# A change to a kernel

A Trainium2 kernel in raw Bass. Each change is traced through the code before it is run; then its result is given, and at the end why.

## The inputs

From the reference program:

~~~python
D_MODEL = 1024
BATCH = 1
SEQ = 256
DEPTH = 1
SSM_WIDTH = D_MODEL // 2
SSM_GROUP = 16
SSM_GROUPS = SSM_WIDTH // SSM_GROUP
SSM_STATE = 64
DT_MIN = 1e-3
DT_MAX = 1e-1
ATTN_HEADS = 8
HEAD_DIM = 64
ATTN_WIDTH = ATTN_HEADS * HEAD_DIM
MOBA_BLOCK = 256
MOBA_TOPK = 3
Q_CHUNK = 64
ROPE_THETA = 500000.0
ROT_DIM = HEAD_DIM // 4
IN_WIDTH = SSM_WIDTH + 3 * ATTN_WIDTH + 2 * D_MODEL
N_EXPERTS = 32
TOP_K = 4
D_FF = D_MODEL
SWIGLU_LIMIT = 7.0
SWIGLU_ALPHA = 1.702
EXPERT_ROWS = 256
RMS_EPS = 1e-5
kernel_name = 'hybrid_s5_moba_moe_block'
_drawn_inputs = setup_inputs
def setup_inputs(seed: int = 0) -> dict:
    key = jax.random.key(seed)
    ks = jax.random.split(key, 32)
    f32 = jnp.float32
    L, D, G, P, C = DEPTH, D_MODEL, SSM_GROUPS, SSM_STATE, SSM_GROUP
    def nrm(k, shape, scale):
        return jax.random.normal(k, shape, f32) * scale
    u01 = jax.random.uniform(ks[8], (L, G), f32)
    return {
        'x': nrm(ks[0], (BATCH, SEQ, D), 1.0),
        'c': nrm(ks[1], (BATCH, D), 1.0),
        'w_ada': nrm(ks[2], (L, D, 6 * D), D ** -0.5),
        'b_ada': nrm(ks[3], (L, 6 * D), 0.01),
        'g_mix': 1.0 + nrm(ks[4], (L, D), 0.01),
        'w_in': nrm(ks[5], (L, D, IN_WIDTH), D ** -0.5),
        'ssm_a_re': -0.5 + nrm(ks[6], (L, G, P), 0.01),
        'ssm_a_im': math.pi * jnp.arange(P, dtype=f32) + nrm(ks[7], (L, G, P), 0.01),
        'ssm_log_dt': math.log(DT_MIN) + u01 * (math.log(DT_MAX) - math.log(DT_MIN)),
        'ssm_b_re': nrm(ks[9], (L, G, P, C), (2 * C) ** -0.5),
        'ssm_b_im': nrm(ks[10], (L, G, P, C), (2 * C) ** -0.5),
        'ssm_c_re': nrm(ks[11], (L, G, C, P), (2 * P) ** -0.5),
        'ssm_c_im': nrm(ks[12], (L, G, C, P), (2 * P) ** -0.5),
        'ssm_d': nrm(ks[13], (L, SSM_WIDTH), 1.0),
        'w_glu': nrm(ks[14], (L, SSM_WIDTH, 2 * D), SSM_WIDTH ** -0.5),
        'w_attn_o': nrm(ks[15], (L, ATTN_WIDTH, D), ATTN_WIDTH ** -0.5),
        'w_out': nrm(ks[16], (L, D, D), D ** -0.5),
        'g_ffn': 1.0 + nrm(ks[17], (L, D), 0.01),
        'w_router': nrm(ks[18], (L, D, N_EXPERTS), D ** -0.5),
        'b_router': nrm(ks[19], (L, N_EXPERTS), 0.01),
        'w_gu': nrm(ks[20], (L, N_EXPERTS, D, 2 * D_FF), D ** -0.5),
        'b_gu': nrm(ks[21], (L, N_EXPERTS, 2 * D_FF), 0.01),
        'w_down': nrm(ks[22], (L, N_EXPERTS, D_FF, D), D_FF ** -0.5),
        'b_down': nrm(ks[23], (L, N_EXPERTS, D), 0.01),
        'g_final': 1.0 + nrm(ks[24], (D,), 0.01),
    }
def setup_inputs(seed=0):
    import zlib
    import numpy as np
    out = dict(_drawn_inputs(seed))
    spreads = {}
    factors = {'g_mix': 6.193,
     'ssm_a_re': 64.0,
     'ssm_log_dt': 20.947,
     'ssm_b_re': 22.472,
     'ssm_b_im': 32.195,
     'ssm_c_re': 25.152,
     'ssm_c_im': 22.018,
     'b_gu': 40.565,
     'b_down': 56.534,
     'g_final': 33.396,
     'ssm_a_im': 5.989,
     'g_ffn': 6.719,
     'b_router': 6.316}
    for name, (base, spread) in spreads.items():
        noise = np.random.default_rng([zlib.crc32(name.encode()), seed]).standard_normal(out[name].shape)
        drawn = base * np.exp(spread * noise) if base else spread * noise
        out[name] = jnp.asarray(drawn.astype(out[name].dtype))
    for name, factor in factors.items():
        out[name] = (out[name] * factor).astype(out[name].dtype)
    return out
~~~

## The kernel

This version passes the check below. Parts that the changes do not touch are left out, as marked.

~~~python
from contextlib import ExitStack
import numpy as np
import concourse.bass as bass
from concourse import mybir
F32 = mybir.dt.float32
I32 = mybir.dt.int32
ALU = mybir.AluOpType
ACT = mybir.ActivationFunctionType
AX = mybir.AxisListType
P = 128
D = 1024
T = 256
TT = T // P
KD = D // P
# ... lines 15 to 19 left out
EXPERTS, TOPK = 32, 4
CAP = 64
OVER = 15
ITEMS = EXPERTS + OVER
# ... lines 24 to 27 left out
LIMIT, ALPHA = 7.0, 1.702
THETA = 500000.0
HALF = HD // 8
TWO_PI = 2.0 * np.pi
ROUND = 1.5 * 2.0 ** 23
# ... lines 33 to 38 stand in the diff
    c = np.zeros((P, C_ALL), np.float32)
    p = np.arange(P)
# ... lines 41 to 64 left out
def build(nc, x, c, w_ada, b_ada, g_mix, w_in, a_re, a_im, log_dt, b_re, b_im, c_re, c_im, ssm_d,
# ... lines 66 to 68 left out
    def sb(name, shape, dt=F32):
        return ctx.enter_context(nc.sbuf_tensor(name, shape, dt))
    def sem(name):
        return ctx.enter_context(nc.semaphore(name))
    ring = sb("ring", [P, SLOTS, SLOT])
    x_tok = sb("x_tok", [P, TT, D])
    xn_tok = sb("xn_tok", [P, TT, D])
    hT = sb("hT", [P, KD, T])
    cst = sb("cst", [P, C_ALL])
    ones = sb("ones", [P, P])
    cols = sb("cols", [P, R_ALL])
    mod = sb("mod", [P, 6 * KD])
# ... lines 81 to 86 stand in the diff
    at = [0]
    def cut(n):
        at[0] += n
        assert at[0] <= zone.shape[1]
        return zone[:, at[0] - n:at[0]]
    ecos = cut(ST * T).rearrange("p (s t) -> p s t", s=ST)
    esin = cut(ST * T).rearrange("p (s t) -> p s t", s=ST)
    uT = cut(KW * T).rearrange("p (m t) -> p m t", m=KW)
# ... lines 95 to 97 left out
    v_tok = cut(TT * W).rearrange("p (i n) -> p i n", i=TT)
    gaT = xn_tok[:, :, :].rearrange("p i d -> p (i d)").rearrange("p (m t) -> p m t", m=KD)
    gbT = cut(KD * T).rearrange("p (m t) -> p m t", m=KD)
    z = cut(4 * 512).rearrange("p (b r n) -> p b r n", b=2, r=2)
    BT = cut(2 * KW * P).rearrange("p (r m n) -> p r m n", r=2, m=KW)
    CT = cut(2 * KW * P).rearrange("p (r m n) -> p r m n", r=2, m=KW)
    gates = z.rearrange("p b r n -> p (b r n)")
    gate_mix, gate_ffn = gates[:, 0:D], gates[:, D:2 * D]
# ... lines 106 to 111 stand in the diff
    mergedT = esin.rearrange("p s t -> p (s t)")[:, 0:2048].rearrange("p (m t) -> p m t", m=KD)
    ybT = esin.rearrange("p s t -> p (s t)")[:, 2048:4096].rearrange("p (m t) -> p m t", m=KD)
    prob = tmp[:, :, 0:3 * P]
    probT = xs[:, :, 0, 0:3 * P]
    mx = sb("mx", [P, 2, 4])
# ... lines 117 to 122 left out
    sprm = sb("sprm", [P, 5, ST])
    blk = z.rearrange("p b r n -> p (b r n)")
    Bblk = blk[:, 0:1024].rearrange("p (r s q c) -> p r s q c", r=2, s=ST, q=2)
    Cblk = blk[:, 1024:2048].rearrange("p (r m q n) -> p r m q n", r=2, m=KW, q=2)
# ... lines 127 to 147 stand in the diff
    rt = sb("rt", [P, 6, TT, EXPERTS])
# ... lines 149 to 155 stand in the diff
    icnt = sb("icnt", [1, 2], I32)
    ps = ctx.enter_context(nc.psum_tensor("ps", [P, 8, 512], F32))
    arrived = [sem(f"arrived{s}") for s in range(SLOTS)]
# ... lines 159 to 172 stand in the diff
        count = [0]
        def link(ins):
            count[0] += 1
            ins.then_inc(s, 1)
            eng.wait_ge(s, count[0])
# ... lines 178 to 209 left out
    PIECE_ADA1, PIECE_IN, PIECE_ADA2, PIECE_GLU, PIECE_AO, PIECE_OUT = 0, 8, 24, 40, 44, 46
    GU_PIECES, DN_PIECES = 8, 4
# ... lines 212 to 215 left out
    with nc.Block() as block:
        @block.sync
        def _(sp):
            sp.dma_start(rows[R_C:R_C + KD, :], c.rearrange("a (k p) -> (a k) p", p=P)).then_inc(S["rows_in"], 16)
            sp.dma_start(rows[R_GMIX:R_GMIX + KD, :], g_mix.rearrange("a (k p) -> (a k) p", p=P)).then_inc(S["rows_in"], 16)
            sp.dma_start(rows[R_GFFN:R_GFFN + KD, :], g_ffn.rearrange("a (k p) -> (a k) p", p=P)).then_inc(S["rows_in"], 16)
            sp.dma_start(rows[R_ADA:R_ADA + 6 * KD, :], b_ada.rearrange("a (k p) -> (a k) p", p=P)).then_inc(S["rows_in"], 16)
            sp.dma_start(rows[R_D:R_D + KW, :], ssm_d.rearrange("a (k p) -> (a k) p", p=P)).then_inc(S["rows_in"], 16)
            sp.dma_start(cst[:, :], const).then_inc(S["const_in"], 16)
            for n, src in enumerate(pieces):
                if n >= SLOTS:
                    sp.wait_ge(w_used, n - SLOTS + 1)
# ... lines 228 to 230 left out
            def expert_load(item, e):
                gu = w_gu[0, bass.ds(e, 1)].rearrange("e (k p) n -> p (e k) n", p=P)
                dn = w_down[0, bass.ds(e, 1)].rearrange("e (k p) n -> p (e k) n", p=P)
                for j in range(SLOTS):
                    sp.wait_ge(w_used, item * SLOTS + (PRE + j - SLOTS + 1))
# ... lines 236 to 239 left out
            sp.wait_ge(S["item_sb"], 4)
# ... lines 241 to 244 left out
            sp.wait_ge(S["fin_out"], TT)
# ... lines 246 to 248 left out
        def _(pe):
            mm = nc.tensor.matmul
# ... lines 251 to 253 left out
            pe.wait_ge(S["const_in"], 16)
            nc.tensor.transpose(ps[:, 7, 0:R_ALL], rows[:, :], cst[0:R_ALL, C_ID:C_ID + R_ALL]).then_inc(S["cols_up"], 1)
            pe.wait_ge(S["ssm_rows"], 1)
            for j in range(5):
# ... lines 258 to 272 stand in the diff
                for i in range(TT):
                    last = nc.tensor.transpose(ps[:, k // 2, (k % 2) * T + P * i:(k % 2) * T + P * i + P],
                                               xn_tok[:, i, P * k:P * k + P], ident)
            last.then_inc(S["xT_up"], 1)
# ... lines 277 to 282 left out
            last.then_inc(S["BT_up"], 1)
            for r in range(2):
                pe.wait_ge(S[f"Cblk{r}_set"], 1)
                if r == 0:
                    pe.wait_ge(S["mod1_sb"], 1)
# ... lines 288 to 291 left out
            def proj(g, h):
# ... lines 293 to 296 left out
                if h == 0:
                    if g < 2:
                        pe.wait_ge(S["h_sb"], KD)
# ... lines 300 to 310 left out
                last.then_inc(w_used, 1)
            def b_u(j):
                if j == 0:
                    pe.wait_ge(S["proj_sb"], 1)
                    pe.wait_ge(S["BT_sb"], 1)
                    pe.wait_ge(S["CT0_sb"], 1)
                    pe.wait_ge(S["CT1_sb"], 1)
# ... lines 318 to 326 left out
            def c_x(j):
                pe.wait_ge(S["xs_set"], j + 1)
                if j == 0:
                    pe.wait_ge(S["BT_sb"], 1)
# ... lines 331 to 344 left out
            def scores(h):
# ... lines 346 to 351 left out
                mm(ps[:, b, P:3 * P], qT[a:a + HD, m, P:T], kT[a:a + HD, m, :], start=True, stop=True,
                   skip_group_check=True).then_inc(S["sc_up"], 1)
            def weigh(h):
# ... lines 355 to 360 left out
                mm(ps[a:a + HD, b, 0:T], v_tok[:, 0, HD * h:HD * h + HD], probT[:, h % 2, 0:T], start=True, stop=False,
                   skip_group_check=True)
                mm(ps[a:a + HD, b, P:T], v_tok[:, 1, HD * h:HD * h + HD], probT[:, h % 2, T:3 * P], start=False, stop=True,
                   skip_group_check=True).then_inc(S["o_up"], 1)
# ... lines 365 to 370 left out
            for g, h in steps:
                proj(g, h)
                for what, j in fill.get((g, h), []):
# ... lines 374 to 379 left out
                    elif what == "s":
                        scores(j)
# ... lines 382 to 390 stand in the diff
            pe.wait_ge(S["proj_sb"], 8)
            for j, t in enumerate((GT1, GT2)):
                for k in range(KD):
                    b = (2, 0)[j] + k // 4
                    last = mm(ps[:, b, P * (k % 4):P * (k % 4) + P], mod[:, t + k:t + k + 1].to_broadcast([P, P]), ident,
                              start=True, stop=True, skip_group_check=True)
                last.then_inc(S["row_up"], 1)
            weigh(7)
            for n, b in enumerate((0, 2, 4, 6)):
# ... lines 400 to 409 left out
                last.then_inc(w_used, 1)
            for n in range(2):
# ... lines 412 to 418 left out
                last.then_inc(w_used, 1)
            for n in range(4):
# ... lines 421 to 424 left out
                pe.wait_ge(S["merged"], 1 if n < 2 else 2)
# ... lines 426 to 431 left out
                last.then_inc(w_used, 1)
            pe.wait_ge(S["xn2"], TT)
# ... lines 434 to 448 left out
            pe.wait_ge(S["sel_set"], 1)
# ... lines 450 to 454 left out
            mm(ps[0:EXPERTS, 6, 0:1], sel[:, 1, :], ones[:, 0:1], start=False, stop=True, skip_group_check=True).then_inc(S["pos_up"], 1)
            pe.wait_ge(S["pos_sb"], 1)
# ... lines 457 to 459 left out
            last.then_inc(S["rT_up"], 1)
            pe.wait_ge(S["extra_set"], 1)
            mm(ps[0:EXPERTS, 6, 1:2], cst[0:EXPERTS, C_TRI32:C_TRI32 + EXPERTS], chunk[:, 3:4], start=True, stop=True,
               skip_group_check=True)
            mm(ps[0:1, 6, 2:3], ones[0:EXPERTS, 0:1], chunk[:, 3:4], start=True, stop=True,
               skip_group_check=True).then_inc(S["cum_up"], 1)
            pe.wait_ge(S["hot_set"], 1)
            pe.wait_ge(S["rT_sb"], 1)
# ... lines 468 to 547 stand in the diff
        def _(act):
            link = linker(act, S["lnA"])
# ... lines 550 to 556 left out
            nc.scalar.activation(ldt[:, :], ldt[:, :], ACT.Exp).then_inc(S["dt_set"], 1)
            act.wait_ge(S["lrdt_set"], 1)
            nc.scalar.activation(sprow[:, 0, :], sprow[:, 5, :], ACT.Exp).then_inc(S["mag_set"], 1)
            act.wait_ge(S["angle_set"], 1)
            nc.scalar.activation(sprow[:, 2, :], sprow[:, 6, :], ACT.Sin).then_inc(S["trig_set"], 1)
            nc.scalar.activation(sprow[:, 7, :], sprow[:, 6, :], ACT.Sin, scale=0.5).then_inc(S["trig_set"], 1)
            act.wait_ge(S["cols_sb"], 1)
            link(nc.scalar.activation(cond[:, :], cols[:, R_C:R_C + KD], ACT.Sigmoid))
            act.wait_ge(S["x_in"], 16)
            act.wait_ge(S["lnD"], 1)
            for i in range(TT):
# ... lines 568 to 573 stand in the diff
                act.wait_ge(S[f"CT{r}_up"], 1)
                nc.scalar.activation(CT[:, r].rearrange("p m n -> p (m n)"), ps[:, 4 + r, :], ACT.Copy,
                                     scale=(1.0 if r == 0 else -1.0)).then_inc(S[f"CT{r}_sb"], 1)
            def head(h):
# ... lines 578 to 583 left out
                nc.scalar.copy(probT[:, h % 2, :], ps[:, 4 + h % 2, 0:3 * P]).then_inc(S["probsT_sb"], 1)
                act.wait_ge(S["o_up"], h + 1)
                a = HD * (h % 2)
                nc.scalar.copy(oT[a:a + HD, h // 2, :], ps[a:a + HD, 4 + h % 2, 0:T]).then_inc(S["o_sb"], 1)
            for g, dst in enumerate((uT, qT, kT, v_tok, gaT[:, 0:4, :], gaT[:, 4:8, :], gbT[:, 0:4, :], gbT[:, 4:8, :])):
                act.wait_ge(w_used, PIECE_IN + 2 * g + 2)
                nc.scalar.copy(dst, ps[:, 2 * (g % 2):2 * (g % 2) + 2, :].rearrange(
                    "p b (m t) -> p (b m) t", t=dst.shape[2])).then_inc(S["proj_sb"], 1)
                if g == 5:
# ... lines 593 to 599 stand in the diff
                act.wait_ge(S["row_up"], j + 1)
                nc.scalar.copy(dst[:, :], ps[:, (2, 0)[j]:(2, 0)[j] + 2, :].rearrange("p b n -> p (b n)")).then_inc(S["row_sb"], 1)
# ... lines 602 to 606 left out
            for h in range(2):
                act.wait_ge(w_used, PIECE_GLU + 2 * h + 2)
                if h == 1:
                    act.wait_ge(S["ya_set"], 1)
                nc.scalar.activation(sigb, ps[:, 4 * h + 2:4 * h + 4, :].rearrange("p b (m t) -> p (b m) t", t=T), ACT.Sigmoid).then_inc(S["sigb_set"], 1)
# ... lines 612 to 617 stand in the diff
            for i in range(TT):
                act.wait_ge(S["x1"], i + 1)
                nc.scalar.activation(hT[:, 4 * i:4 * i + 4, :].rearrange("p k t -> p (k t)"), x_tok[:, i, :], ACT.Square,
# ... lines 621 to 640 stand in the diff
            act.wait_ge(S["item_sb"], 4)
# ... lines 642 to 658 stand in the diff
                nc.scalar.activation(xn_tok[:, i, :], x_tok[:, i, :], ACT.Square,
                                     accum_out=stat[:, 0, i:i + 1]).then_inc(S["lnA"], 1)
                act.wait_ge(S["lnA"], 6 + i)
                nc.scalar.activation(stat[:, 1, i:i + 1], stat[:, 0, i:i + 1], ACT.Sqrt, bias=stat[:, 3, 0:1], scale=1.0 / D).then_inc(S["sq3"], 1)
        @block.gpsimd
        def _(pool):
            nc.gpsimd.memset(ones[:, :], 1.0).then_inc(S["ones_set"], 1)
# ... lines 666 to 674 left out
            pool.engine_nop().then_inc(S["phase_lo"], 1)
            for j in range(8):
# ... lines 677 to 680 left out
                t = ptmp[:, :].rearrange("p (s t) -> p s t", s=2)
# ... lines 682 to 686 left out
                link(nc.gpsimd.tensor_tensor(xr, xr, t, ALU.subtract))
                link(nc.gpsimd.tensor_tensor(xi, zr, sn, ALU.mult))
# ... lines 689 to 706 stand in the diff
                return ap.rearrange("s (q n) -> s q n", q=2)
            V.tensor_tensor(two(row(5)), two(are[:, :]), dtb, ALU.mult).then_inc(S["lrdt_set"], 1)
            link(V.tensor_tensor(two(row(6)), two(aim[:, :]), dtb, ALU.mult))
            link(V.tensor_scalar(row(8), row(6), 1.0 / TWO_PI, ROUND, ALU.mult, ALU.add))
            link(V.tensor_scalar(row(8), row(8), -ROUND, None, ALU.add))
# ... lines 712 to 717 left out
            V.tensor_scalar(row(6), row(6), float(np.float32(3.1415925)), -float(np.float32(3.1415925)), ALU.min, ALU.max).then_inc(S["angle_set"], 1)
            dve.wait_ge(S["mag_set"], 1)
            dve.wait_ge(S["trig_set"], 2)
# ... lines 721 to 731 left out
            link(V.tensor_tensor(row(11), row(11), row(12), ALU.add))
            link(V.tensor_tensor(row(3), row(11), row(10), ALU.mult))
            link(V.tensor_tensor(row(11), row(9), are[:, :], ALU.mult))
            link(V.tensor_tensor(row(12), row(8), aim[:, :], ALU.mult))
            link(V.tensor_tensor(row(11), row(11), row(12), ALU.subtract))
# ... lines 737 to 743 stand in the diff
            dve.wait_ge(S["bc_in"], 64)
            dve.wait_ge(S["const_in"], 16)
            cr = sprm[:, 3, :].unsqueeze(2).to_broadcast([P, ST, C])
            ci = sprm[:, 4, :].unsqueeze(2).to_broadcast([P, ST, C])
# ... lines 748 to 758 left out
            for r in range(2):
                for q in range(2):
                    last = V.tensor_scalar(Cblk[:, r, :, q, :], c_in[:, r], cst[:, C_MC + q:C_MC + q + 1], None, ALU.mult)
# ... lines 762 to 764 left out
                if r == 0:
                    dve.wait_ge(S["sq1"], 1)
# ... lines 767 to 774 stand in the diff
                    for k in range(KD):
                        V.tensor_scalar(hT[:, k, :], ps[:, k // 2, (k % 2) * T:(k % 2) * T + T], scale1[:, k:k + 1],
                                        mod[:, SH1 + k:SH1 + k + 1], ALU.mult, ALU.add).then_inc(S["h_sb"], 1)
            dve.wait_ge(S["BT_up"], 1)
            dve.wait_ge(S["CT1_up"], 1)
            dve.wait_ge(S["phase_lo"], 1)
            square(V, link, T // 2)
            double(V, link, T // 2, tmp)
            V.engine_nop().then_inc(S["phases"], 1)
# ... lines 784 to 835 left out
            def skip():
                dve.wait_ge(S["xs_read"], 8)
                dve.wait_ge(S["xs_set"], 8)
                for m in range(KW):
                    last = V.scalar_tensor_tensor(yaT[:, m, :], uT[:, m, :], cols[:, R_D + m:R_D + m + 1],
                                                  ps[:, 6 + m // 2, (m % 2) * T:(m % 2) * T + T], ALU.mult, ALU.add)
                    if m < KW - 1:
                        link(last)
                last.then_inc(S["y_skip"], 1)
# ... lines 845 to 855 stand in the diff
            dve.wait_ge(S["mod2_sb"], 1)
            link(V.scalar_tensor_tensor(scale2[:, :], mod[:, SC2:SC2 + KD], 1.0, cols[:, R_GFFN:R_GFFN + KD], ALU.add, ALU.mult))
# ... lines 858 to 863 left out
            for h in range(2):
# ... lines 865 to 867 left out
                dve.wait_ge(w_used, PIECE_AO + h + 1)
# ... lines 869 to 871 left out
                V.tensor_tensor(mergedT[:, m4, :], mergedT[:, m4, :], ybT[:, m4, :], ALU.add).then_inc(S["merged"], 1)
            dve.wait_ge(w_used, PRE)
            dve.wait_ge(S["row_sb"], 2)
            for i in range(TT):
                scr = xn_tok[:, i, :]
                link(V.tensor_tensor(scr, ps[:, 4 + 2 * i:6 + 2 * i, :].rearrange("p b n -> p (b n)"), gate_mix[:, :], ALU.mult))
                V.tensor_tensor(x_tok[:, i, :], x_tok[:, i, :], scr, ALU.add).then_inc(S["x1"], 1)
            dve.wait_ge(S["x1"], TT)
            dve.wait_ge(S["sq2"], 1)
# ... lines 881 to 886 stand in the diff
                                 brt[:, :].unsqueeze(1).to_broadcast([P, TT, EXPERTS]), ALU.add))
            for i in range(TT):
                link(V.max(top[:, i, :], lg[:, i, :]))
            V.tensor_scalar(rs[:, :, 0:1], top[:, :, 0:1], -1.0, None, ALU.mult).then_inc(S["top_set"], 1)
# ... lines 891 to 903 left out
            last.then_inc(S["sel_set"], 1)
            dve.wait_ge(S["sel_set"], 1)
            dve.wait_ge(S["ex_set"], TT)
# ... lines 907 to 911 left out
            dve.wait_ge(S["pos_up"], 1)
            V.scalar_tensor_tensor(pos, ps[:, 5, 0:TT * EXPERTS].rearrange("p (i e) -> p i e", i=TT), 1.0, sel,
                                   ALU.add, ALU.mult).then_inc(S["pos_sb"], 1)
            link(V.tensor_copy(chunk[:, 0:1], ps[0:EXPERTS, 6, 0:1]))
            link(V.tensor_scalar(chunk[:, 3:4], chunk[:, 0:1], float(CAP), None, ALU.is_gt))
            link(V.tensor_scalar(chunk[:, 1:2], chunk[:, 0:1], float(2 * CAP), None, ALU.is_gt))
            link(V.tensor_scalar(chunk[:, 2:3], chunk[:, 0:1], float(3 * CAP), None, ALU.is_gt))
            link(V.tensor_tensor(chunk[:, 3:4], chunk[:, 3:4], chunk[:, 1:2], ALU.add))
            V.tensor_tensor(chunk[:, 3:4], chunk[:, 3:4], chunk[:, 2:3], ALU.add).then_inc(S["extra_set"], 1)
            dve.wait_ge(S["extra_set"], 1)
            dve.wait_ge(S["cum_up"], 1)
# ... lines 923 to 936 stand in the diff
            dve.wait_ge(S["item_up"], 1)
            V.tensor_copy(posI[:, :, 1:1 + ITEMS], ps[:, 4, 0:TT * 48].rearrange("p (i n) -> p i n", i=TT)[:, :, 0:ITEMS]).then_inc(S["item_sb"], 1)
            V.tensor_copy(wI[:, :, 1:1 + ITEMS], ps[:, 5, 0:TT * 48].rearrange("p (i n) -> p i n", i=TT)[:, :, 0:ITEMS]).then_inc(S["item_sb"], 1)
            V.tensor_copy(itab[:, 0:ITEMS], ps[0:1, 6, 8:8 + ITEMS]).then_inc(S["item_sb"], 1)
            V.tensor_scalar(icnt[:, 0:1], ps[0:1, 6, 2:3], float(EXPERTS), None, ALU.add).then_inc(S["item_sb"], 1)
            dve.wait_ge(S["item_sb"], 4)
            slots = cst[:, C_SLOT:C_SLOT + CAP]
            def choose(col):
                for t in range(TT):
                    last = V.tensor_scalar(pick[:, t, :], slots, posI[:, t, bass.ds(col, 1)], None, ALU.is_equal)
                    last.then_inc(S["pick_half" if t == 0 else "pick_set"], 1)
            def modulated(done):
                dve.wait_ge(S["hg_up"], done)
                V.tensor_tensor(hg, ps[:, 2, :].rearrange("p (f s) -> p f s", f=KD),
                                scale2[:, :].unsqueeze(2).to_broadcast([P, KD, CAP]), ALU.mult).then_inc(S["hg_half"], 1)
                dve.wait_ge(S["hg_half"], done)
                V.tensor_tensor(hg, hg, mod[:, SH2:SH2 + KD].unsqueeze(2).to_broadcast([P, KD, CAP]), ALU.add).then_inc(S["hg_sb"], 1)
# ... lines 954 to 967 stand in the diff
                        dve.wait_ge(S["comb_up"], i * 4 + (2 * t + h + 1))
                        V.tensor_tensor(acc[:, t, 512 * h:512 * h + 512], acc[:, t, 512 * h:512 * h + 512], ps[:, 6 + h, :],
                                        ALU.add).then_inc(S["comb_add"], 1)
            with dve.Fori(0, ITEMS) as i:
                with dve.If(i < count):
                    dve.wait_ge(S["hg_up"], i + 1)
# ... lines 974 to 992 stand in the diff
            add_item(count)
            for i in range(TT):
                dve.wait_ge(S["comb_add"], count * 4 + 4)
                link(V.tensor_tensor(acc[:, i, :], acc[:, i, :], gate_ffn[:, :], ALU.mult))
                V.tensor_tensor(x_tok[:, i, :], x_tok[:, i, :], acc[:, i, :], ALU.add).then_inc(S["fin"], 1)
            for i in range(TT):
                dve.wait_ge(S["sq3"], i + 1)
                link(V.reciprocal(stat[:, 2, i:i + 1], stat[:, 1, i:i + 1]))
                V.scalar_tensor_tensor(x_tok[:, i, :], x_tok[:, i, :], stat[:, 2, i:i + 1], gfin, ALU.mult, ALU.mult).then_inc(S["fin_out"], 1)
# ... lines 1002 to 1016 left out
~~~

## The check

Each version is built for the chip and then run in the instruction-level simulator with its race detector on. The run must end, and the outputs must be finite and agree with the reference within bounds. A version can fail by a data race, a semaphore race, a deadlock, NaN or inf, wrong values, a read of memory that it has not written, or a refusal by the build. The simulator fills memory that was never written with NaN and refuses most reads of bytes that still belong to an earlier tile.

## Change 1, to the kernel above

~~~diff
--- before.py
+++ after.py
@@ -33,6 +33,7 @@
 C_ID, C_COS, C_SIN, C_ROT, C_TRI, C_CAUSAL = 0, 128, 384, 640, 768, 896
 C_SLOT, C_TRI32, C_ID32, C_Q, C_E, C_MB, C_MC = 1280, 1344, 1376, 1408, 1424, 1425, 1427
 C_ALL = 1429
+BF16 = mybir.dt.bfloat16
 R_C, R_GMIX, R_GFFN, R_ADA, R_D, R_ALL = 0, 8, 16, 24, 72, 76
 SH1, SC1, GT1, SH2, SC2, GT2 = (8 * j for j in range(6))
 def constants():
@@ -81,6 +82,7 @@
     scale1 = sb("scale1", [P, KD])
     scale2 = sb("scale2", [P, KD])
     cond = sb("cond", [P, KD])
+    condb = sb("condb", [P, KD, 32])
     stat = sb("stat", [P, 4, TT])
     ident = cst[:, C_ID:C_ID + P]
     zone = sb("zone", [P, 19456])
@@ -106,6 +108,7 @@
     xs = sb("xs", [P, 2, 2, 512])
     tmp = sb("tmp", [P, 2, 512])
     ptmp = sb("ptmp", [P, 512])
+    modrow = ptmp
     gluT = ecos.rearrange("p s t -> p (s t)")[:, 0:KW * T].rearrange("p (m t) -> p m t", m=KW)
     yaT = ecos.rearrange("p s t -> p (s t)")[:, 1024:3072].rearrange("p (m t) -> p m t", m=KD)
     sigb = ecos.rearrange("p s t -> p (s t)")[:, 3072:4096].rearrange("p (m t) -> p m t", m=KW)
@@ -127,21 +130,20 @@
     at[0] = 0
     acc = cut(TT * D).rearrange("p (i n) -> p i n", i=TT)
     hg = cut(KD * CAP).rearrange("p (f s) -> p f s", f=KD)
-    gate = cut(KD * CAP).rearrange("p (f s) -> p f s", f=KD)
-    up = cut(KD * CAP).rearrange("p (f s) -> p f s", f=KD)
-    sig = cut(KD * CAP).rearrange("p (f s) -> p f s", f=KD)
-    actT = cut(KD * CAP).rearrange("p (f s) -> p f s", f=KD)
-    ysb = cut(KD * CAP).rearrange("p (f s) -> p f s", f=KD)
-    y_slot = cut(D)
-    pick = cut(TT * CAP).rearrange("p (i s) -> p i s", i=TT)
-    pickw = cut(TT * CAP).rearrange("p (i s) -> p i s", i=TT)
-    pickwT = cut(T)
+    gate, up, sig = cut(D // 2), cut(D // 2), cut(D // 2)
+    act_ = cut(D // 2)
+    actT = cut(D // 2).rearrange("p (j h s) -> p j h s", j=4, h=2)
+    ysb = cut(D // 2)
+    pickw = cut(2 * TT * P).rearrange("p (i h n) -> p i h n", i=TT, h=2)
+    pickwT = cut(2 * T).rearrange("p (h t) -> p h t", h=2)
+    pick = cut(TT * CAP // 2).bitcast(BF16).rearrange("p (i s) -> p i s", i=TT)
+    hotb = cut(CAP)
     bgu_rows = cut(2 * D)
     bdn_rows = cut(D)
     gfin = cut(D)
-    bguI = cut(2 * KD * 48).rearrange("p (m i) -> p m i", m=2 * KD)
+    xpart = cut(3 * TT * D // 2).bitcast(BF16).rearrange("p (c i d) -> p c i d", c=3, i=TT)
     wr = cut(KD * EXPERTS).rearrange("p (k e) -> p k e", k=KD)
-    rowT = cut(2 * T)[0:EXPERTS, :].rearrange("p (j t) -> p j t", j=2)
+    rowT = cut(2 * T).rearrange("p (j t) -> p j t", j=2)
     assert at[0] <= 4096 * 2 + 1024 * 5 + 2048
     brt = sb("brt", [P, EXPERTS])
     lg = sb("lg", [P, TT, EXPERTS])
@@ -149,7 +151,8 @@
     top = sb("top", [P, TT, 8])
     rs = sb("rs", [P, TT, 4])
     chunk = sb("chunk", [EXPERTS, 8])
-    hot = sb("hot", [EXPERTS, 3, 48])
+    gate_rest = zone[:, 0:TT * D].rearrange("p (i d) -> p i d", i=TT)
+    hot = sb("hot", [P, 3, 48])
     posI = sb("posI", [P, TT, COLS])
     wI = sb("wI", [P, TT, COLS])
     itab = sb("itab", [1, 48], I32)
@@ -159,14 +162,14 @@
     w_used = sem("w_used")
     names = """x_in const_in rows_in ssm_in bc_in late_in out_stored
         ones_set cols_up cols_sb cond_set ssm_rows sprm_up sprm_sb Bblk_set Cblk0_set Cblk1_set
-        BT_up CT0_up CT1_up BT_sb CT0_sb CT1_sb phases mod1_up mod1_sb sq1 xn1 xT_up h_sb
+        BT_up CT0_up CT1_up BT_sb CT0_sb CT1_sb phases mod_up modrow_sb modT_up mod1_sb sq1 xn1 xT_up h_sb
         proj_up proj_sb bu_up bu_read scanned z_read xs_set xs_read rot_up rot_read rope_set
         sc_up sc_read negmax expd probs probsT_up probsT_sb o_up o_sb mod2_up mod2_sb row_up row_sb y_up y_skip gelu
         sig_ga sig_gb a_up sigb_set ya_set yb_up yb_used merged out_up x1 sq2 xn2 x2T_up h2_sb logit_up
-        logit_sb top_set ex_set sel_set pos_up pos_sb rT_up rT_sb extra_set cum_up hot_set item_up item_sb bg_up
-        bg_sb bias_up acc_set pick_set hg_up hg_sb gu_up gated sig_set act_set y_dn y_sb pickw_set pwT_up
-        pwT_sb yT_up yT_sb comb_up comb_add ysb_zero exp_end fin sq3 fin_out
-        dt_set mag_set trig_set lrdt_set angle_set phase_lo pick_half pickw_half hg_half gate_b up_b up_c gate_s
+        logit_sb top_set ex_set sel_set pos_up pos_sb rT_up rT_sb extra_set cum_up hot_set item_up item_sb zeroed
+        hotb_set bias_up acc_set pick_set hg_up hg_sb gu_up gated sig_set act_set y_dn y_sb pickw_set pwT_up
+        pwT_sb actT_up actT_sb comb_up comb_add ysb_zero exp_end fin sq3 fin_out
+        dt_set mag_set trig_set lrdt_set angle_set phase_lo pick_half pickw_half hg_half gates_up up_c gate_s xh_set xr_set xm_set x_split
         lnD lnA lnP cond_half""".split()
     S = {n: sem(n) for n in names}
     def linker(eng, s):
@@ -258,15 +261,18 @@
                 last = nc.tensor.transpose(ps[:, 6, ST * j:ST * j + ST], sprow[:, j, :], cst[0:ST, C_ID:C_ID + ST])
             last.then_inc(S["sprm_up"], 1)
             pe.wait_ge(S["cond_set"], 1)
-            def modulation(first, bank, at):
+            def modulation(first, bank, n):
                 for k in range(KD):
                     take(first + k)
                     w = slot(first + k, 1)
-                    for m in range(2 * KD):
-                        last = mm(ps[:, bank, at + m:at + m + 1], w[:, 0, P * m:P * m + P], cond[:, k:k + 1],
-                                  start=(k == 0 and m == 0), stop=(k == KD - 1), skip_group_check=True)
+                    for j in range(4):
+                        last = mm(ps[32 * j:32 * j + 32, bank, :], condb[:, k, :], w[:, 0, 512 * j:512 * j + 512],
+                                  start=(k == 0), stop=(k == KD - 1), skip_group_check=True)
                     last.then_inc(w_used, 1)
-                return last
+                pe.wait_ge(S["modrow_sb"], n + 1)
+                for cb in range(4):
+                    last = nc.tensor.transpose(ps[:, bank, P * cb:P * cb + P], modrow[:, P * cb:P * cb + P], ident)
+                last.then_inc(S["modT_up"], 1)
             modulation(PIECE_ADA1, 5, 0)
             pe.wait_ge(S["xn1"], TT)
             for k in range(KD):
@@ -382,9 +388,9 @@
                     else:
                         weigh(j)
             pe.wait_ge(S["proj_sb"], 7)
-            modulation(PIECE_ADA2, 0, 0)
+            modulation(PIECE_ADA2, 0, 1)
             weigh(4), scores(5)
-            modulation(PIECE_ADA2 + KD, 1, 0)
+            modulation(PIECE_ADA2 + KD, 1, 2)
             weigh(5), scores(6)
             weigh(6), scores(7)
             pe.wait_ge(S["mod2_sb"], 1)
@@ -468,80 +474,81 @@
             for i in range(TT):
                 mm(ps[:, 4, 48 * i:48 * i + ITEMS], rowT[:, 0, P * i:P * i + P], hot[:, 0, 0:ITEMS], start=True, stop=False,
                    skip_group_check=True)
-                mm(ps[:, 4, 48 * i:48 * i + ITEMS], ones[0:EXPERTS, :], hot[:, 1, 0:ITEMS], start=False, stop=True,
+                mm(ps[:, 4, 48 * i:48 * i + ITEMS], ones[:, :], hot[:, 1, 0:ITEMS], start=False, stop=True,
                    skip_group_check=True)
                 mm(ps[:, 5, 48 * i:48 * i + ITEMS], rowT[:, 1, P * i:P * i + P], hot[:, 0, 0:ITEMS], start=True, stop=True,
                    skip_group_check=True)
-            mm(ps[0:1, 6, 8:8 + ITEMS], cst[0:EXPERTS, C_E:C_E + 1], hot[:, 0, 0:ITEMS], start=True, stop=True,
+            mm(ps[0:1, 6, 8:8 + ITEMS], cst[:, C_E:C_E + 1], hot[:, 0, 0:ITEMS], start=True, stop=True,
                skip_group_check=True).then_inc(S["item_up"], 1)
             def gather():
                 for f in range(KD):
                     for i in range(TT):
-                        last = mm(ps[:, 2, CAP * f:CAP * f + CAP], xn_tok[:, i, P * f:P * f + P], pick[:, i, :],
-                                  start=(i == 0), stop=(i == TT - 1), skip_group_check=True)
+                        for c in range(3):
+                            last = mm(ps[:, 2, CAP * f:CAP * f + CAP], xpart[:, c, i, P * f:P * f + P], pick[:, i, :],
+                                      start=(i == 0 and c == 0), stop=(i == TT - 1 and c == 2), skip_group_check=True)
                 last.then_inc(S["hg_up"], 1)
             pe.wait_ge(S["pick_set"], 1)
+            pe.wait_ge(S["x_split"], 1)
             gather()
-            for m in range(2 * KD):
-                last = mm(ps[:, m // 8, 48 * (m % 8):48 * (m % 8) + ITEMS], bgu_rows[0:EXPERTS, P * m:P * m + P], hot[:, 0, 0:ITEMS],
-                          start=True, stop=True, skip_group_check=True)
-            last.then_inc(S["bg_up"], 1)
             pe.wait_ge(S["item_sb"], 4)
             for i in range(TT):
                 if i == 1:
                     pe.wait_ge(S["acc_set"], 1)
                 for h in range(2):
-                    last = mm(ps[:, 6 + h, :], rowT[:, 1, P * i:P * i + P], bdn_rows[0:EXPERTS, 512 * h:512 * h + 512],
+                    last = mm(ps[:, 6 + h, :], rowT[:, 1, P * i:P * i + P], bdn_rows[:, 512 * h:512 * h + 512],
                               start=True, stop=True)
                 last.then_inc(S["bias_up"], 1)
-            pe.wait_ge(S["bg_sb"], 1)
             pe.wait_ge(S["ysb_zero"], 1)
             pe.wait_ge(S["acc_set"], 2)
             count = pe.value_load(icnt[0:1, 0:1], min_val=EXPERTS, max_val=ITEMS)
             def combine(i):
+                pe.wait_ge(S["pickw_set"], i + 1)
+                for t in range(TT):
+                    for h in range(2):
+                        last = nc.tensor.transpose(ps[:, 5, T * h + P * t:T * h + P * t + P], pickw[:, t, h, :], ident)
+                last.then_inc(S["pwT_up"], 1)
                 pe.wait_ge(S["y_sb"], i)
-                pe.wait_ge(S["pickw_set"], i + 1)
-                pe.wait_ge(S["const_in"], 16)
-                for t in range(TT):
-                    last = nc.tensor.transpose(ps[0:CAP, 4, P * t:P * t + P], pickw[:, t, :], ident)
-                last.then_inc(S["pwT_up"], 1)
-                for h in range(2):
-                    pe.wait_ge(S["yT_sb"], i * 2 + h)
-                    pe.wait_ge(S["const_in"], 16)
-                    for f in range(4):
-                        last = nc.tensor.transpose(ps[0:CAP, 5, P * f:P * f + P], ysb[:, 4 * h + f, :], ident)
-                    last.then_inc(S["yT_up"], 1)
                 pe.wait_ge(S["pwT_sb"], i + 1)
-                pe.wait_ge(S["yT_sb"], i * 2 + 2)
                 for t in range(TT):
                     for h in range(2):
                         if t + h:
                             pe.wait_ge(S["comb_add"], i * 4 + (2 * t + h - 1))
                         else:
                             pe.wait_ge(S["comb_add"], i * 4)
-                        mm(ps[:, 6 + h, :], pickwT[0:CAP, P * t:P * t + P], y_slot[0:CAP, 512 * h:512 * h + 512],
-                           start=True, stop=True).then_inc(S["comb_up"], 1)
+                        mm(ps[:, 6 + h, :], pickwT[:, h, P * t:P * t + P], ysb, start=True, stop=True).then_inc(S["comb_up"], 1)
             with pe.Fori(0, ITEMS) as i:
                 with pe.If(i < count):
+                    pe.wait_ge(S["hotb_set"], i + 1)
+                    for b in range(2):
+                        for h in range(2):
+                            mm(ps[CAP * h:CAP * h + CAP, b, :], hotb, bgu_rows[:, D * b + 512 * h:D * b + 512 * h + 512],
+                               start=True, stop=False, skip_group_check=True)
                     pe.wait_ge(S["hg_sb"], i + 1)
                     for j in range(GU_PIECES):
                         pe.wait_ge(arrived[slot_of[j]], i * 16 + 16 * (round_of[j] + 1))
                         w = slot(PRE + j, 1)
-                        for m in range(2 * KD):
-                            last = mm(ps[:, m // 8, CAP * (m % 8):CAP * (m % 8) + CAP], w[:, 0, P * m:P * m + P], hg[:, j, :],
-                                      start=(j == 0 and m % 8 == 0), stop=(j == GU_PIECES - 1), skip_group_check=True)
+                        for b in range(2):
+                            for h in range(2):
+                                last = mm(ps[CAP * h:CAP * h + CAP, b, :], hg[:, j, :],
+                                          w[:, 0, D * b + 512 * h:D * b + 512 * h + 512],
+                                          start=False, stop=(j == GU_PIECES - 1), skip_group_check=True)
                         last.then_inc(w_used, 1)
                     pe.wait_ge(S["pick_set"], i + 2)
                     gather()
                     combine(i)
                     pe.wait_ge(S["act_set"], i + 1)
+                    for j in range(4):
+                        last = nc.tensor.transpose(ps[:, 4, P * j:P * j + P], act_[:, P * j:P * j + P], ident)
+                    last.then_inc(S["actT_up"], 1)
+                    pe.wait_ge(S["actT_sb"], i + 1)
                     for j in range(DN_PIECES):
                         pe.wait_ge(arrived[slot_of[GU_PIECES + j]], i * 16 + 16 * (round_of[GU_PIECES + j] + 1))
                         w = slot(PRE + GU_PIECES + j, 2)
                         for kk in range(2):
-                            for m in range(KD):
-                                last = mm(ps[:, 3, CAP * m:CAP * m + CAP], w[:, kk, P * m:P * m + P], actT[:, 2 * j + kk, :],
-                                          start=(j == 0 and kk == 0 and m == 0), stop=(j == 3 and kk == 1), skip_group_check=True)
+                            k = 2 * j + kk
+                            for h in range(2):
+                                last = mm(ps[CAP * h:CAP * h + CAP, 3, :], actT[:, k % 4, k // 4, :], w[:, kk, 512 * h:512 * h + 512],
+                                          start=(k == 0), stop=(k == KD - 1), skip_group_check=True)
                         last.then_inc(w_used, 1)
             combine(count)
         @block.scalar
@@ -568,6 +575,10 @@
                 link(nc.scalar.activation(hT[:, 4 * i:4 * i + 4, :].rearrange("p k t -> p (k t)"), x_tok[:, i, :], ACT.Square,
                                           accum_out=stat[:, 0, i:i + 1]))
             nc.scalar.activation(stat[:, 1, :], stat[:, 0, :], ACT.Sqrt, bias=stat[:, 3, 0:1], scale=1.0 / D).then_inc(S["sq1"], 1)
+            def row_copy(n):
+                act.wait_ge(w_used, (KD, PIECE_ADA2 + KD, PIECE_ADA2 + 2 * KD)[n])
+                nc.scalar.copy(modrow[:, :], ps[:, (5, 0, 1)[n], :]).then_inc(S["modrow_sb"], 1)
+            row_copy(0)
             act.wait_ge(S["BT_up"], 1)
             nc.scalar.copy(BT[:, :, :, :].rearrange("p r m n -> p (r m n)"), ps[:, 6:8, :].rearrange("p b n -> p (b n)")).then_inc(S["BT_sb"], 1)
             for r in range(2):
@@ -593,7 +604,9 @@
                     head(0), head(1)
                 if g == 6:
                     head(2), head(3)
+            row_copy(1)
             head(4)
+            row_copy(2)
             head(5)
             head(6)
             for j, dst in enumerate((gate_mix, gate_ffn)):
@@ -612,6 +625,7 @@
             act.wait_ge(S["merged"], 2)
             act.dma_start(wr[:, :, :], w_router[0].rearrange("(k p) e -> p k e", p=P)).then_inc(S["late_in"], 16)
             act.dma_start(brt[:, :], b_router.to_broadcast([P, EXPERTS])).then_inc(S["late_in"], 16)
+            act.wait_ge(S["zeroed"], 1)
             act.dma_start(bgu_rows[0:EXPERTS, :], b_gu[0]).then_inc(S["late_in"], 16)
             act.dma_start(bdn_rows[0:EXPERTS, :], b_down[0]).then_inc(S["late_in"], 16)
             act.dma_start(gfin, g_final.rearrange("(a d) -> a d", a=1).to_broadcast([P, D])).then_inc(S["late_in"], 16)
@@ -621,20 +635,21 @@
                                      accum_out=stat[:, 0, i:i + 1]).then_inc(S["lnA"], 1)
             act.wait_ge(S["lnA"], 5)
             nc.scalar.activation(stat[:, 1, :], stat[:, 0, :], ACT.Sqrt, bias=stat[:, 3, 0:1], scale=1.0 / D).then_inc(S["sq2"], 1)
+            act.wait_ge(S["xn2"], TT)
+            nc.scalar.copy(xpart[:, 0], xn_tok[:, :, :]).then_inc(S["xh_set"], 1)
             act.wait_ge(S["x2T_up"], 1)
             for k in range(KD):
                 nc.scalar.activation(hT[:, k, :], ps[:, k // 2, (k % 2) * T:(k % 2) * T + T], ACT.Identity,
                                      bias=mod[:, SH2 + k:SH2 + k + 1], scale=scale2[:, k:k + 1]).then_inc(S["h2_sb"], 1)
+            act.wait_ge(S["xr_set"], 1)
+            nc.scalar.copy(xpart[:, 1], gate_rest).then_inc(S["xm_set"], 1)
             act.wait_ge(S["top_set"], 1)
             for i in range(TT):
                 nc.scalar.activation(rt[:, 3, i, :], lg[:, i, :], ACT.Exp, bias=rs[:, i, 0:1]).then_inc(S["ex_set"], 1)
             act.wait_ge(S["rT_up"], 1)
-            nc.scalar.copy(rowT[:, :, :].rearrange("p j t -> p (j t)"), ps[0:EXPERTS, 7, :]).then_inc(S["rT_sb"], 1)
-            act.wait_ge(S["bg_up"], 1)
-            for b in range(2):
-                last = nc.scalar.copy(bguI[:, 8 * b:8 * b + 8, 0:ITEMS],
-                                      ps[:, b, 0:8 * 48].rearrange("p (m i) -> p m i", m=8)[:, :, 0:ITEMS])
-            last.then_inc(S["bg_sb"], 1)
+            act.wait_ge(S["zeroed"], 1)
+            nc.scalar.copy(rowT[0:EXPERTS, :, :].rearrange("p j t -> p (j t)"), ps[0:EXPERTS, 7, :]).then_inc(S["rT_sb"], 1)
+            act.wait_ge(S["x_split"], 1)
             for i in range(TT):
                 act.wait_ge(S["bias_up"], i + 1)
                 nc.scalar.copy(acc[:, i, :], ps[:, 6:8, :].rearrange("p b n -> p (b n)")).then_inc(S["acc_set"], 1)
@@ -642,17 +657,16 @@
             count = act.value_load(icnt[0:1, 0:1], min_val=EXPERTS, max_val=ITEMS)
             def combine_copies(i):
                 act.wait_ge(S["pwT_up"], i + 1)
-                nc.scalar.copy(pickwT[0:CAP, :], ps[0:CAP, 4, 0:T]).then_inc(S["pwT_sb"], 1)
-                for h in range(2):
-                    act.wait_ge(S["yT_up"], i * 2 + (h + 1))
-                    nc.scalar.copy(y_slot[0:CAP, 512 * h:512 * h + 512], ps[0:CAP, 5, :]).then_inc(S["yT_sb"], 1)
+                nc.scalar.copy(pickwT.rearrange("p h t -> p (h t)"), ps[:, 5, :]).then_inc(S["pwT_sb"], 1)
             with act.Fori(0, ITEMS) as i:
                 with act.If(i < count):
                     act.wait_ge(S["gated"], i + 1)
                     nc.scalar.activation(sig, gate, ACT.Sigmoid, scale=ALPHA).then_inc(S["sig_set"], 1)
                     combine_copies(i)
+                    act.wait_ge(S["actT_up"], i + 1)
+                    nc.scalar.copy(actT.rearrange("p j h s -> p (j h s)"), ps[:, 4, :]).then_inc(S["actT_sb"], 1)
                     act.wait_ge(w_used, i * SLOTS + (PRE + SLOTS))
-                    nc.scalar.copy(ysb, ps[:, 3, :].rearrange("p (f s) -> p f s", f=KD)).then_inc(S["y_sb"], 1)
+                    nc.scalar.copy(ysb, ps[:, 3, :]).then_inc(S["y_sb"], 1)
             combine_copies(count)
             for i in range(TT):
                 act.wait_ge(S["fin"], i + 1)
@@ -689,18 +703,28 @@
                 link(nc.gpsimd.tensor_tensor(t, zi, cs, ALU.mult))
                 nc.gpsimd.tensor_tensor(xi, xi, t, ALU.add).then_inc(S["xs_set"], 1)
                 pool.wait_ge(S["xs_set"], j + 1)
+            pool.wait_ge(S["merged"], 2)
+            for dst in (bgu_rows, bdn_rows):
+                link(nc.gpsimd.memset(dst, 0.0))
+            nc.gpsimd.memset(rowT, 0.0).then_inc(S["zeroed"], 1)
             pool.wait_ge(w_used, PRE)
+            link(nc.gpsimd.memset(pickw, 0.0))
             nc.gpsimd.memset(ysb, 0.0).then_inc(S["ysb_zero"], 1)
         @block.vector
         def _(dve):
             link = linker(dve, S["lnD"])
             V = nc.vector
             link(V.memset(stat[:, 3, :], EPS))
+            link(V.memset(hot[:, :, :], 0.0))
             dve.wait_ge(S["cols_up"], 1)
             V.tensor_copy(cols[:, :], ps[:, 7, 0:R_ALL]).then_inc(S["cols_sb"], 1)
             dve.wait_ge(S["dt_set"], 1)
             dve.wait_ge(S["ssm_in"], 48)
             dtb = ldt[:, :].unsqueeze(2).to_broadcast([ST, 2, N])
+            def mod_group(ap, n):
+                return ap[:, 2 * KD * n:2 * KD * (n + 1)].rearrange("p (j c) -> p c j", j=4)
+            def modT(bank):
+                return ps[:, bank, :].rearrange("p (c j r) -> p c j r", c=4, j=4)[:, :, :, 0]
             def row(j):
                 return sprow[:, j, :]
             def two(ap):
@@ -737,7 +761,8 @@
             V.tensor_tensor(row(4), row(11), row(10), ALU.mult).then_inc(S["ssm_rows"], 1)
             dve.wait_ge(S["lnA"], 1)
             dve.wait_ge(S["cols_sb"], 1)
-            V.tensor_tensor(cond[:, :], cond[:, :], cols[:, R_C:R_C + KD], ALU.mult).then_inc(S["cond_set"], 1)
+            link(V.tensor_tensor(cond[:, :], cond[:, :], cols[:, R_C:R_C + KD], ALU.mult))
+            V.tensor_copy(condb[:, :, :], cond[:, :].unsqueeze(2).to_broadcast([P, KD, 32])).then_inc(S["cond_set"], 1)
             dve.wait_ge(S["sprm_up"], 1)
             V.tensor_copy(sprm[:, :, :].rearrange("p j s -> p (j s)"), ps[:, 6, 0:5 * ST]).then_inc(S["sprm_sb"], 1)
             dve.wait_ge(S["sprm_sb"], 1)
@@ -767,8 +792,8 @@
                     link(V.reciprocal(stat[:, 2, :], stat[:, 1, :]))
                     for i in range(TT):
                         V.tensor_scalar(xn_tok[:, i, :], x_tok[:, i, :], stat[:, 2, i:i + 1], None, ALU.mult).then_inc(S["xn1"], 1)
-                    dve.wait_ge(w_used, KD)
-                    V.tensor_tensor(mod[:, 0:2 * KD], ps[:, 5, 0:2 * KD], cols[:, R_ADA:R_ADA + 2 * KD], ALU.add).then_inc(S["mod1_sb"], 1)
+                    dve.wait_ge(S["modT_up"], 1)
+                    V.tensor_tensor(mod_group(mod, 0), modT(5), mod_group(cols[:, R_ADA:R_ADA + 6 * KD], 0), ALU.add).then_inc(S["mod1_sb"], 1)
                     dve.wait_ge(S["mod1_sb"], 1)
                     link(V.scalar_tensor_tensor(scale1[:, :], mod[:, SC1:SC1 + KD], 1.0, cols[:, R_GMIX:R_GMIX + KD], ALU.add, ALU.mult))
                     dve.wait_ge(S["xT_up"], 1)
@@ -845,11 +870,10 @@
             skip()
             for h in range(6):
                 head(h)
-            dve.wait_ge(w_used, PIECE_ADA2 + 2 * KD)
-            for j in range(2):
-                a = 2 * KD * (j + 1)
-                last = V.tensor_tensor(mod[:, a:a + 2 * KD], ps[:, j, 0:2 * KD], cols[:, R_ADA + a:R_ADA + a + 2 * KD], ALU.add)
-                if j == 0:
+            for n in (1, 2):
+                dve.wait_ge(S["modT_up"], n + 1)
+                last = V.tensor_tensor(mod_group(mod, n), modT(n - 1), mod_group(cols[:, R_ADA:R_ADA + 6 * KD], n), ALU.add)
+                if n == 1:
                     link(last)
             last.then_inc(S["mod2_sb"], 1)
             head(6), head(7)
@@ -881,6 +905,8 @@
             link(V.reciprocal(stat[:, 2, :], stat[:, 1, :]))
             for i in range(TT):
                 V.tensor_scalar(xn_tok[:, i, :], x_tok[:, i, :], stat[:, 2, i:i + 1], None, ALU.mult).then_inc(S["xn2"], 1)
+            dve.wait_ge(S["xh_set"], 1)
+            V.tensor_tensor(gate_rest, xn_tok[:, :, :], xpart[:, 0], ALU.subtract).then_inc(S["xr_set"], 1)
             sel, pos, wgt, ex, eq, run = (rt[:, j] for j in range(6))
             dve.wait_ge(S["logit_up"], 1)
             link(V.tensor_tensor(lg[:, :, :], ps[:, 4, 0:TT * EXPERTS].rearrange("p (i e) -> p i e", i=TT),
@@ -923,14 +949,16 @@
             link(V.tensor_copy(chunk[:, 4:5], ps[0:EXPERTS, 6, 1:2]))
             link(V.tensor_tensor(chunk[:, 5:6], chunk[:, 4:5], chunk[:, 3:4], ALU.subtract))
             iq = cst[0:EXPERTS, C_Q:C_Q + OVER]
-            oh, base, hs = hot[:, 0, EXPERTS:ITEMS], hot[:, 1, EXPERTS:ITEMS], hot[:, 2, EXPERTS:ITEMS]
+            oh, base, hs = (hot[0:EXPERTS, j, EXPERTS:ITEMS] for j in range(3))
             link(V.tensor_scalar(oh, iq, chunk[:, 5:6], None, ALU.is_ge))
             link(V.tensor_scalar(hs, iq, chunk[:, 4:5], None, ALU.is_lt))
             link(V.tensor_tensor(oh, oh, hs, ALU.mult))
             link(V.tensor_scalar(base, iq, chunk[:, 5:6], 1.0, ALU.subtract, ALU.add))
             link(V.scalar_tensor_tensor(base, base, -float(CAP), oh, ALU.mult, ALU.mult))
-            link(V.memset(hot[:, 1, 0:EXPERTS], 0.0))
-            V.tensor_copy(hot[:, 0, 0:EXPERTS], cst[0:EXPERTS, C_ID32:C_ID32 + EXPERTS]).then_inc(S["hot_set"], 1)
+            V.tensor_copy(hot[0:EXPERTS, 0, 0:EXPERTS], cst[0:EXPERTS, C_ID32:C_ID32 + EXPERTS]).then_inc(S["hot_set"], 1)
+            dve.wait_ge(S["xm_set"], 1)
+            V.tensor_tensor(xpart[:, 2], gate_rest, xpart[:, 1], ALU.subtract).then_inc(S["x_split"], 1)
+            dve.wait_ge(S["x_split"], 1)
             for col in (0, COLS - 1):
                 link(V.memset(posI[:, :, col:col + 1], 0.0))
                 link(V.memset(wI[:, :, col:col + 1], 0.0))
@@ -954,14 +982,18 @@
             choose(1)
             modulated(1)
             dve.wait_ge(S["acc_set"], TT)
-            dve.wait_ge(S["bg_sb"], 1)
             count = dve.value_load(icnt[0:1, 0:1], min_val=EXPERTS, max_val=ITEMS)
             def weights_of(col, i):
                 dve.wait_ge(S["pwT_up"], i)
                 for t in range(TT):
-                    last = V.tensor_scalar(pickw[:, t, :], slots, posI[:, t, bass.ds(col, 1)], wI[:, t, bass.ds(col, 1)],
-                                           ALU.is_equal, ALU.mult)
-                    last.then_inc(S["pickw_half" if t == 0 else "pickw_set"], 1)
+                    for h in range(2):
+                        last = V.tensor_scalar(pickw[:, t, h, CAP * h:CAP * h + CAP], slots, posI[:, t, bass.ds(col, 1)],
+                                               wI[:, t, bass.ds(col, 1)], ALU.is_equal, ALU.mult)
+                        last.then_inc(S["pickw_set" if t + h == 2 else "pickw_half"], 1)
+            def expert_of(i):
+                V.tensor_copy(hotb, hot[:, 0, bass.ds(i, 1)].to_broadcast([P, CAP])).then_inc(S["hotb_set"], 1)
+            expert_of(0)
+            dve.wait_ge(S["ysb_zero"], 1)
             def add_item(i):
                 for t in range(TT):
                     for h in range(2):
@@ -974,19 +1006,14 @@
                     choose(i + 2)
                     weights_of(i, i)
                     dve.wait_ge(w_used, i * SLOTS + (PRE + GU_PIECES))
-                    V.tensor_tensor(gate, ps[:, 0, :].rearrange("p (f s) -> p f s", f=KD),
-                                    bguI[:, 0:KD, bass.ds(i, 1)].to_broadcast([P, KD, CAP]), ALU.add).then_inc(S["gate_b"], 1)
-                    dve.wait_ge(S["gate_b"], i + 1)
-                    V.tensor_scalar(gate, gate, LIMIT, None, ALU.min).then_inc(S["gated"], 1)
-                    V.tensor_tensor(up, ps[:, 1, :].rearrange("p (f s) -> p f s", f=KD),
-                                    bguI[:, KD:2 * KD, bass.ds(i, 1)].to_broadcast([P, KD, CAP]), ALU.add).then_inc(S["up_b"], 1)
-                    dve.wait_ge(S["up_b"], i + 1)
-                    V.tensor_scalar(up, up, LIMIT, -LIMIT, ALU.min, ALU.max).then_inc(S["up_c"], 1)
+                    V.tensor_scalar(gate, ps[:, 0, :], LIMIT, None, ALU.min).then_inc(S["gated"], 1)
+                    V.tensor_scalar(up, ps[:, 1, :], LIMIT, -LIMIT, ALU.min, ALU.max).then_inc(S["up_c"], 1)
                     dve.wait_ge(S["sig_set"], i + 1)
                     V.tensor_tensor(gate, gate, sig, ALU.mult).then_inc(S["gate_s"], 1)
                     dve.wait_ge(S["gate_s"], i + 1)
                     dve.wait_ge(S["up_c"], i + 1)
-                    V.scalar_tensor_tensor(actT, up, 1.0, gate, ALU.add, ALU.mult).then_inc(S["act_set"], 1)
+                    V.scalar_tensor_tensor(act_, up, 1.0, gate, ALU.add, ALU.mult).then_inc(S["act_set"], 1)
+                    expert_of(i + 1)
                     modulated(i + 2)
                     add_item(i)
             weights_of(count, count)
~~~

### Trace

**1. Hunks.**
- Constants: `BF16`.
- Buffers: `condb` [P,8,32]; `modrow = ptmp`; the expert zone is recut; `hot` grows to 128 partitions; `gate_rest` aliases zone 0:2048.
- Semaphores: adds `modrow_sb`, `modT_up`, `zeroed`, `hotb_set`, `actT_*`, `xh/xr/xm_set`, `x_split`; drops `bg_*`, `yT_*`, `gate_b`, `up_b`.
- PE: modulation as rows in banks 5, 0, 1 with transposes; K=128 item matmuls; bf16 gather in bank 2; tokens on partitions in banks 0, 1, 3; transposes in banks 4, 5.
- ACT: `row_copy`, two split copies, `rowT`, `pickwT`, `actT`, `ysb` copies.
- Pool: memsets of `bgu_rows`, `bdn_rows`, `rowT`, `pickw`.
- DVE: `hot` memset, `condb`, modulation reads, third split part, `pickw`, `expert_of`, gating on [P,512].

**2. Modulation indices.** Row 32j of the bank holds columns 512j..512j+511. The transpose for cb puts column 512j+128cb+p at partition p, position 128cb+32j, so m=4j+cb. `modT` takes r=0 and gives [c,j]; `mod_group` gives 4j+c. For c=2, j=3 both name 14. The four start flags act on four different quadrants, so none clears another's bits, by the Trainium skill's page "PSUM — Partial Sum Buffer".

**3. Does modulation deadlock?** n=0: PE waits `modrow_sb` 1; ACT's `row_copy(0)` waits `w_used` 8, raised by PE just before, and sits after `sq1`, whose inputs do not need PE. n=1: ACT has passed heads 0-3 and group 7, and `row_copy(1)` waits for 32. PE then runs `weigh(4), scores(5)`, which need ACT head(4), next on ACT. n=2: `row_copy(2)` waits for 40 after head(4). DVE head(5) needs `scores(5)`, issued before the third modulation. DVE then waits `modT_up` 2 and 3, ahead of head(6). Nothing circles, provided the hidden fill list issues weigh(3) and scores(4) before that point, as the old tail implied.

**4. Banks of modulation.** Bank 5: ACT reads before `modrow_sb`, PE transposes after it, DVE reads after `modT_up`, and CT waits `mod1_sb`. Bank 0 is free after `proj_sb` 7, and is rewritten by the row broadcast only after `mod2_sb`. Bank 1 has the same guards.

**5. Is `ptmp` free when `modrow` is written?** For n=1, ACT has finished head(0), which follows DVE `skip()` and its `xs_set` 8, so Pool's last use is over. Pool's loop starts behind scan data that PE produces after the first transposes. For n=0 the question is Pool's phase doubling before `phase_lo`: its scratch is in left-out lines. If it were `ptmp`, nothing printed would order it with `row_copy(0)`. The DVE call passes `tmp`, a [P,2,512] view, while `ptmp` is flat; that does not decide it. This stays open.

**6. Link counts.** `link(V.memset(hot...))` makes lnD reach 2; ACT waits lnD 1, met by the `stat` memset alone because the link waits first. No link is added on ACT, so the waits for lnA 5 and 6+i keep their meaning.

**7. Zone sum.** acc 2048, hg 2560, gate/up/sig 4096, act_ 4608, actT 5120, ysb 5632, pickw 6144, pickwT 6656, pick 6720, hotb 6784, bgu 8832, bdn 9856, gfin 10880, xpart 13952, wr 14208, rowT 14720. The assert allows 15360, so the gates in z stay clear.

**8. SBUF bytes.** Ring 12×8192=98304, x/xn/hT 24576, zone 77824, xs/tmp/ptmp 14336, cst 5716, and visible small tensors about 5.1 KB come to about 225.9 KB of 229376. `condb` adds 1024. Left-out tensors may own or alias space, so the total cannot be formed. The margin is narrow but not shown to be broken.

**9. Overlaid lifetimes.** Pool clears bgu, bdn and rowT after `merged` 2, when ybT, uT and, as far as printed, gbT have been consumed. ACT loads rows 0:32 after `zeroed` and waits it before copying `rowT`. `pickw` and `ysb` lie over mergedT, and Pool waits `w_used` PRE, the end of the out projection. `gate_rest` lies over yaT, consumed before `merged`; ACT writes acc only after `x_split`. The `late_in` wait protecting PE's bias reads is in left-out lines.

**10. Rows 32:128 at K=128.** `hot` is cleared whole; rowT and bdn are cleared before loading. cst is a finite zero-based table, and `ones` is full. Every padded product is a finite number times zero.

**11. Split.** ACT writes part 0 after `xn2`; DVE subtracts after `xh_set`; ACT writes part 1 after `xr_set`; DVE writes part 2 after `xm_set`. PE waits `x_split`. ACT's `xr_set` wait comes before `top_set`, and DVE issues `xr_set` before its top work, so there is no cycle. Three bf16 parts carry an fp32 value closely, and 0/1 picks are exact. Both matmul operands are bf16. Start fires only at i=0, c=0; later groups clear bits of finished columns, not data.

**12. Expert bias and up/gate.** `hotb` is the one-hot of item i's expert over 64 columns, so the matmul writes b_gu to each token row. Item 0 waits `hotb_set` 1 from `expert_of(0)`; item 20 waits 21, given by item 19. The largest index is 47, inside 48 and zeroed. Banks 0/1 for item i+1 are reopened after `hotb_set` i+2, behind DVE's waits for `sig_set` and `up_c`, so both reads are over. DVE rewrites `hotb` after `w_used` shows PE finished with it.

**13. Down.** act_ row 64h+s, column n is feature 512h+n. Transpose j gives chunk 4h+j; `actT[:, k % 4, k // 4, :]` gives chunk k. k=5 reads j=1, h=1, right. Starts at k=0 hit quadrants 0-1 and 2-3 separately. PE's act_ wait and ACT's `actT_up` order reuse of bank 4 and actT.

**14. Combine.** `pickw` for h fills columns 64h..64h+63 and Pool's zeros hold the rest; DVE waits `ysb_zero`, which follows the linked memset. `pickw_set` fires at t=1, h=1 only, once per item. Over K=128, ysb rows of the other half meet zeros. At item 0 ysb is zero. Bank 5 is reused after `pwT_sb`; PE waits `item_sb` 4 for its older reader. Bank 3 is reopened after `y_sb` i. The last call waits `y_sb` count, which the last item supplies.

**15. Loop cycle.** PE gathers, then combines, waiting for `comb_add` 4i+1; DVE reaches `add_item(i)` after `sig_set` and `hg_up` i+2, both already obtainable. ACT's `pwT_up` wait precedes `actT_up`, in PE's own order. It runs through.

**16. Weighing.** No printed line yields a failure. The riskiest new access is the first write to `modrow`, and its closing line is not printed; space is second. For later rows DVE's `xs_set` 8 wait closes it. The forecast is that the version passes, with a data race on `ptmp` as the main alternative.

Verdict before the run: it passes the check (chance of passing: 75 in 100).

### Result

The version passed the check.

## Why change 1 passed

A near version deadlocked:

~~~text
DeadlockException: Deadlock detected!
simulate(): machine quiescent with 60 timeline(s) still parked — deadlock:
  core 0 I-1518: parked on SemWait { wait: SyncWait { sync_type: semaphore, id: 130, ant_name: Some("BT_up"), wait_mode: sem_ge_imm, wait_value: Some(1), wait_reg: None }, receive_overhead_ns: 8 }
  core 0 I-1856: parked on SemWait { wait: SyncWait { sync_type: semaphore, id: 149, ant_name: Some("scanned"), wait_mode: sem_ge_imm, wait_value: Some(1), wait_reg: None }, receive_overhead_ns: 35 }
[cut]
~~~

From that version to this one:

~~~diff
--- before.py
+++ after.py
@@ -579,7 +579,7 @@
                 act.wait_ge(w_used, (KD, PIECE_ADA2 + KD, PIECE_ADA2 + 2 * KD)[n])
                 nc.scalar.copy(modrow[:, :], ps[:, (5, 0, 1)[n], :]).then_inc(S["modrow_sb"], 1)
+            row_copy(0)
             act.wait_ge(S["BT_up"], 1)
             nc.scalar.copy(BT[:, :, :, :].rearrange("p r m n -> p (r m n)"), ps[:, 6:8, :].rearrange("p b n -> p (b n)")).then_inc(S["BT_sb"], 1)
-            row_copy(0)
             for r in range(2):
                 act.wait_ge(S[f"CT{r}_up"], 1)
~~~

The easiest place to break is the new round trip in the first modulation. PE raises `w_used` to 8, then stops at `pe.wait_ge(S["modrow_sb"], n + 1)` with n = 0, before its transposes and before everything that raises `BT_up`. Only ACT's `row_copy(0)` gives that increment. In this version the call stands directly before `act.wait_ge(S["BT_up"], 1)`, and its own wait asks for `w_used` 8, already supplied by PE. So ACT copies, PE goes on, and `BT_up` follows.

The near version differs only in having `row_copy(0)` below the BT copy. There ACT waits for `BT_up` while PE waits for `modrow_sb`: each holds the increment that the other needs. The message shows I-1518 parked on `BT_up` at 1, likely ACT's wait. PE's own entry is not in the printed part. I-1856, parked on `scanned` at 1, is likely a downstream waiter, since the scan needs PE's later matmuls.

The deciding rule comes from the code: each engine takes its own instructions in program order, so an increment placed behind a wait cannot help satisfy that wait. The message confirms the parked wait.

On a chip. No chip run of this version is shown, and a pass in the simulator leaves that open.

The trace in hindsight. The forecast was right. Step 3 decided it: "raised by PE just before". It placed `row_copy(0)` after `sq1` but did not say that it must precede `BT_up`, which is the real danger. Step 16 instead ranked the `modrow` bytes first.

Step 3 is incomplete: ACT also waits `cols_sb`, which needs PE's earlier transpose. Step 15 names `comb_add` 4i+1; the highest wait is 4i+2. Step 9 omits that `gate_rest` also covers `gluT`.

Step 8 guessed the ring's size; the build accepted the space. Steps 3, 5 and 9 left parts to unseen lines. The result settles them for the checker: no `ptmp` race or missing `late_in` wait was reported.

To carry over. When a change puts a copy on another engine in the middle of one engine's sequence, check that the copy stands, on its own engine, before every wait whose increment the first engine gives only after that copy.
